# A change to a kernel

A Trainium2 kernel in Tile. Each change is traced through the code before it is run; then its result is given, and at the end why.

## The inputs

From the reference program:

~~~python
D_MODEL = 1024
BATCH = 1
SEQ = 1024
DEPTH = 2
CHUNK = 64
Q_BLOCK = 128
N_MIXERS = 2
N_HEADS = 16
HEAD_DIM = 64
D_ATT = N_HEADS * HEAD_DIM
SSM_GROUP = 16
D_SSM = D_MODEL
N_GROUPS = D_SSM // SSM_GROUP
STATE = 64
_FF_RAW = -(-8 * D_MODEL // 3)
D_FF = -(-_FF_RAW // 256) * 256
N_FOX = (DEPTH + 1) // 2
N_S5 = DEPTH // 2
EPS = 1e-6
DT_MIN = 1e-3
DT_MAX = 1e-1
kernel_name = 'hybrid_fox_s5_sandwich_trunk'
~~~

The reference program's inputs, by name, type and shape:

~~~text
x: float32 [1, 1024, 1024]
fox_w_in: float32 [1, 1024, 4112]
fox_b_f: float32 [1, 16]
fox_q_gain: float32 [1, 64]
fox_k_gain: float32 [1, 64]
fox_w_out: float32 [1, 1024, 1024]
s5_w_in: float32 [1, 1024, 1024]
s5_log_dt: float32 [1, 64]
s5_lam_re: float32 [1, 64, 64]
s5_lam_im: float32 [1, 64, 64]
s5_b_re: float32 [1, 64, 64, 16]
s5_b_im: float32 [1, 64, 64, 16]
s5_c_re: float32 [1, 64, 16, 64]
s5_c_im: float32 [1, 64, 16, 64]
s5_d: float32 [1, 1024]
s5_w_glu: float32 [1, 1024, 1024]
s5_w_out: float32 [1, 1024, 1024]
mix_pre_gain: float32 [2, 1024]
mix_post_gain: float32 [2, 1024]
ffn_pre_gain: float32 [2, 1024]
ffn_post_gain: float32 [2, 1024]
ffn_w_gate: float32 [2, 1024, 2816]
ffn_w_up: float32 [2, 1024, 2816]
ffn_w_down: float32 [2, 2816, 1024]
~~~

## The kernel

This version passes the check below. Parts that the changes do not touch are left out, as marked.

~~~python
import math
from contextlib import ExitStack
import concourse.bass as bass
import concourse.tile as tile
from concourse import mybir
from concourse.masks import make_identity
from concourse._compat import with_exitstack
F32 = mybir.dt.float32
F32R = mybir.dt.float32r
AF = mybir.ActivationFunctionType
ALU = mybir.AluOpType
P = 128
D = 1024
NT = 8
NH = 16
HD = 64
FF = 2816
NF = FF // P
EPS = 1e-6
NEG = -1e30
NPG = 35
LNEXP = 'natural_log_exp_and_others'
MAGIC = 1.5 * 2.0 ** 23
PROJ = (0, 1)
GP = 0
AX = 1.0
PTB = (2,)
PVB = (3,)
def f32(ap):
    return ap.bitcast(F32)
class Rings:
    def __init__(self, tc, pool, n):
        self.pool, self.n, self.uid, self.r = pool, n, 0, {}
    def set(self, **rings):
        for k, v in rings.items():
            self.r[k] = [list(v), 0]
    def __call__(self, ring, shape=(P, D), dt=F32):
        r = self.r[ring]
        pg = r[0][r[1] % len(r[0])]
        r[1] += 1
        self.uid += 1
        return self.pool.tile(list(shape), dt, tag=f"p{pg}", name=f"{ring}_{self.uid}")
def weave(*streams):
    st = [[g, 0.0, max(t, 1e-6)] for g, t in streams]
    while st:
        s = min(st, key=lambda e: e[1] / e[2])
        try:
            s[1] += next(s[0])
        except StopIteration:
            st.remove(s)
def run(g):
    for _ in g:
        pass
def chain(*gs):
    for g in gs:
        yield from g
class Trunk:
    def __init__(self, ctx, tc, A, out):
        self.tc, self.nc, self.A, self.out = tc, tc.nc, A, out
        nc = self.nc
        mk = lambda name, bufs, **k: ctx.enter_context(tc.tile_pool(name=name, bufs=bufs, **k))
        self.cst = mk("cst", 1)
        self.hp = mk("hp", 4)
        self.pp = mk("pp", 1)
        self.sm = mk("sm", 4)
        self.psS = mk("psS", 2, space=bass.MemoryType.PSUM)
        self.psb = mk("psb", 1, space=bass.MemoryType.PSUM)
        self.dr = mk("dr", 1, space=bass.MemoryType.DRAM)
        self.uid = 0
        self.R = Rings(tc, self.pp, NPG)
        self.R.set(raw=[0, 1, 2], wh=[3, 4], wl=[5, 6])
        self.B = {}
        c = self.cst
        self.ident = c.tile([P, P], F32, name="ident")
        make_identity(nc, self.ident)
        self.eps = c.tile([P, 1], F32, name="eps")
        nc.vector.memset(self.eps, EPS)
        self.one = c.tile([P, 1], F32, name="one")
        nc.vector.memset(self.one, 1.0)
        self.lsub, self.proj = nc.vector, PROJ
        self.W, self.loaded, self.cut, self.taken, self.done = [], [], [], 0, {None}
    def nm(self, s):
        self.uid += 1
        return f"{s}{self.uid}"
    def S(self, name, shape=(P, D)):
        return self.psS.tile(list(shape), F32, tag="S", name=self.nm(name))
    def pb(self, ring, shape=(P, 512)):
        r = self.B.setdefault(ring, [0])
        bank = ring[r[0] % len(ring)]
        r[0] += 1
        return self.psb.tile(list(shape), F32, tag=f"b{bank}", name=self.nm(f"b{bank}_"))
    def small(self, name, shape=(P, 1)):
        return self.sm.tile(list(shape), F32, tag=name, name=self.nm(name))
    def dram(self, name, shape):
        return self.dr.tile(list(shape), F32, tag=name, name=name)
    def bcast(self, v, n, parts=P):
        return bass.AP(tensor=v.tensor, offset=v.offset, ap=[[0, parts], [1, n]])
    def plan(self, *items):
        self.W += items
    def _load(self, i):
        if i < len(self.W) and i == len(self.loaded) and self.W[i][3] in self.done:
            src, shape = self.W[i][:2]
            raw = self.R("raw", shape)
            self.nc.sync.dma_start(raw, src)
            self.loaded.append(raw)
    def _cut(self, i):
        if i < len(self.W) and i == len(self.cut) and self.W[i][4] in self.done:
            self._load(i)
            src, shape, rings = self.W[i][:3]
            raw = self.loaded[i]
            if callable(rings):
                self.cut.append(rings(raw))
            else:
                h, l = self.R(rings[0], shape, F32R), self.R(rings[1], shape, F32R)
                self.split(h, l, raw)
                self.cut.append((h, l))
            self._load(i + 1)
            self._load(i + 2)
    def split(self, h, l, src):
        self.nc.scalar.copy(h, src)
        self.lsub.tensor_sub(l, src, f32(h))
    def take(self, ahead=1):
        i = self.taken
        self.taken += 1
        for j in range(i, i + 1 + ahead):
            self._cut(j)
        return self.cut[i]
    def cols(self, W, col):
        return (W[:, col:col + P].rearrange("(k p) n -> p k n", p=P), (P, 8, P), ("wh", "wl"), None, None)
    def rows(self, W, row, rings):
        return (W[row:row + P, :], (P, D), rings, None, None)
    def mm3(self, ps, lh, ll, rh, rl, start, stop):
        mm = self.nc.tensor.matmul
        mm(ps, lh, rh, start=start, stop=False)
        mm(ps, lh, rl, start=False, stop=False)
        mm(ps, ll, rh, start=False, stop=stop)
    def fm(self, ps, w, hT, half):
        wh, wl = w
        h, l = hT[half]
        for k in range(8):
            self.mm3(ps, wh[:, k, :], wl[:, k, :], h[:, k, :], l[:, k, :], k == 0, k == 7)
            if k % 4 == 3:
                yield 2.6
    def new_hT(self):
        return [tuple(self.hp.tile([P, 8, 512], F32R, tag="H", name=self.nm("hT")) for _ in range(2))
                for _ in range(2)]
    def rstd(self, src, junk, cuts=1, out=None):
        nc = self.nc
        V = nc.vector
        ss, n = self.small("ss"), D // cuts
        for i in range(cuts):
            s = slice(i * n, i * n + n)
            part = self.small("sp") if i else ss
            nc.scalar.activation(junk[:, s], src[:, s], AF.Square, accum_out=part)
            if i:
                V.tensor_add(ss, ss, part)
        rt = self.small("rt")
        self.sqrt = nc.scalar.activation(rt, ss, AF.Sqrt, bias=self.eps, scale=1.0 / D)
        v, t, rr = self.small("vv"), self.small("tt"), self.small("rr") if out is None else out
        V.tensor_scalar(v, ss, -0.5 / D, -0.5 * EPS, op0=ALU.mult, op1=ALU.add)
        V.reciprocal(rr, rt)
        V.scalar_tensor_tensor(t, rr, v, rr, op0=ALU.mult, op1=ALU.mult)
        V.scalar_tensor_tensor(rr, t, 1.5, rr, op0=ALU.add, op1=ALU.mult)
        return rr
    def norm(self, src, gain, out, pool=False):
        nc = self.nc
        rr = self.rstd(src, out)
        if pool:
            nc.gpsimd.tensor_mul(out, src, gain)
            self.poolop = nc.gpsimd.tensor_scalar(out, out, rr, 1.0, op0=ALU.mult, op1=ALU.mult)
        else:
            nc.vector.scalar_tensor_tensor(out, src, rr, gain, op0=ALU.mult, op1=ALU.mult)
    def to_fm(self, xn, hl, banks):
        nc = self.nc
        for k0 in (0, 4):
            ps = self.pb(banks, (P, 4, P))
            for k in range(4):
                nc.tensor.transpose(ps[:, k, :], xn[:, (k0 + k) * P:(k0 + k + 1) * P], self.ident)
            h, l = hl(k0)
            nc.scalar.copy(h, ps)
            nc.vector.tensor_sub(l, ps, f32(h))
    def hT_dst(self, hT, tb):
        h, l = hT[tb // 4]
        c = (tb % 4) * P
        return lambda k0: (h[:, k0:k0 + 4, c:c + P], l[:, k0:k0 + 4, c:c + P])
    def gain(self, ring, v):
        g = self.R(ring)
        self.nc.sync.dma_start(g, self.bcast(v, D))
        return g
    def fox_setup(self):
        nc, A, c = self.nc, self.A, self.cst
        self.bones = c.tile([P, P], F32R, name="bones")
        nc.vector.memset(f32(self.bones), 0.0)
        for i in range(2):
            nc.vector.memset(f32(self.bones[i * 64:i * 64 + 64, i * 64:i * 64 + 64]), 1.0)
        self.cmask = c.tile([P, P], F32, name="cmask")
        nc.gpsimd.memset(self.cmask, 0.0)
        nc.gpsimd.affine_select(out=self.cmask, in_=self.cmask, compare_op=ALU.is_ge, fill=NEG, base=0,
                                pattern=[[-1, P]], channel_multiplier=1)
        self.gcol = []
        for nm_, s in (("fox_q_gain", HD ** -0.5), ("fox_k_gain", 1.0)):
            t = c.tile([P, 1], F32, name=nm_ + "c")
            v = A[nm_]
            for i in range(2):
                nc.sync.dma_start(t[i * 64:i * 64 + 64, :],
                                  bass.AP(tensor=v.tensor, offset=v.offset, ap=[[1, HD], [1, 1]]))
            nc.vector.tensor_scalar_mul(t, t, -0.5 * s)
            self.gcol.append(t)
        self.bf = c.tile([NH, 1], F32, name="bf")
        v = A["fox_b_f"]
        nc.sync.dma_start(self.bf, bass.AP(tensor=v.tensor, offset=v.offset, ap=[[1, NH], [1, 1]]))
        self.wf = self.R("wf", (P, 8, 48), F32R)
        raw = self.R("wr", (P, 8, NH))
        nc.sync.dma_start(raw, A["fox_w_in"][0][:, 4 * D:4 * D + NH].rearrange("(k p) n -> p k n", p=P))
        nc.gpsimd.memset(f32(self.wf[:, :, NH:32]), 0.0)
        nc.gpsimd.tensor_copy(self.wf[:, :, 0:NH], raw)
        nc.gpsimd.tensor_sub(self.wf[:, :, 32:48], raw, f32(self.wf[:, :, 0:NH]))
        self.negc = self.dram("negc", [NH, D])
    def forget_logits(self, hT):
        nc, R = self.nc, self.R
        wfs = self.wf
        z, t1, ones = (R("fg", (NH, D)) for _ in range(3))
        nc.gpsimd.memset(ones, 1.0)
        for hf in range(2):
            ps = self.pb(self.proj)
            h, l = hT[hf]
            for k in range(8):
                if k == 7:
                    for k2 in range(8):
                        nc.tensor.matmul(ps[0:NH], wfs[:, k2, 0:NH], l[:, k2, :], start=False, stop=False)
                nc.tensor.matmul(ps[0:48], wfs[:, k, 0:48], h[:, k, :], start=(k == 0), stop=(k == 7))
            s = slice(hf * 512, hf * 512 + 512)
            nc.scalar.copy(t1[:, s], ps[32:48])
# ... lines 234 to 236 left out
    def forget_sum(self):
        nc = self.nc
        z, t1, ones = self.fgt
        nc.scalar.activation(t1, z, AF.Abs)
        nc.scalar.activation(t1, t1, AF.Exp, scale=-1.0)
        nc.scalar.activation(t1, t1, AF.Ln, bias=self.one[0:NH])
        nc.vector.tensor_scalar_mul(z, z, -1.0)
        nc.vector.scalar_tensor_tensor(t1, z, 0.0, t1, op0=ALU.max, op1=ALU.add)
        nc.vector.tensor_tensor_scan(z, ones, t1, 0.0, op0=ALU.mult, op1=ALU.add)
        nc.sync.dma_start(self.negc, z)
    def qk_proj(self, w, hT, hf, st):
        nc = self.nc
        if "p" not in st:
            st["p"] = [self.R(f"p{i}", dt=F32R) for i in st["pages"]]
        ps = self.pb(self.proj)
        yield from self.fm(ps, w, hT, hf)
        X, Y = st[hf] = self.R("pt", (P, 2, 512)), self.R("pt", (P, 2, 512), F32R)
        nc.scalar.activation(X[:, 0], ps, AF.Square)
        nc.vector.tensor_copy(X[:, 1], ps)
        nc.scalar.copy(Y[:, 0], X[:, 0])
        nc.vector.tensor_sub(Y[:, 1], X[:, 0], f32(Y[:, 0]))
    def qk_norm(self, which, hf, st):
        nc = self.nc
        X, Y = st[hf]
        p2 = self.pb(self.proj)
        nc.tensor.matmul(p2, self.bones, Y[:, 0], start=True, stop=False)
        nc.tensor.matmul(p2, self.bones, Y[:, 1], start=False, stop=True)
        t, qs, r = X[:, 0], X[:, 1], f32(Y[:, 0])
        nc.scalar.activation(Y[:, 0], p2, AF.Ln, bias=self.eps, scale=1.0 / HD)
# ... lines 266 to 281 left out
    def v_proj(self, w, hT, res, between):
# ... lines 283 to 286 left out
        def tr(hf):
            p2 = self.pb(self.proj, (P, 4, 2, HD))
            for i in range(4):
                tb = hf * 4 + i
                nc.tensor.transpose(p2[:, i].rearrange("p a b -> p (a b)"), vf[:, tb * P:tb * P + P], self.ident)
            nc.scalar.copy(vt[hf][:, :, :, 0:HD], p2)
            nc.vector.tensor_sub(vt[hf][:, :, :, HD:P], p2, f32(vt[hf][:, :, :, 0:HD]))
        for hf in range(2):
            ps = self.pb(self.proj)
            yield from self.fm(ps, w, hT, hf)
            nc.scalar.copy(vf[:, hf * 512:hf * 512 + 512], ps)
            if hf:
                tr(0)
                yield 0.5
            else:
                yield from between
        tr(1)
        yield 0.5
    def qkv(self, hT, res, hp):
        v = []
        q = dict(pages=[9, 11] if hp == 0 else self.qkp[0])
        k = dict(pages=[7, 8, 10] if hp == 0 else self.qkp[1])
        self.qkp = [q["pages"][0], k["pages"][0]], ([12, 13, 14] if hp == 0 else self.qkp[2]), [q["pages"][1]] + k["pages"][1:]
        if hp == 0:
            self.lsub = self.nc.gpsimd
            with self.tc.issue_after(self.poolop.ins):
                wq, wk = self.take(), self.take(0)
            self.lsub = self.nc.vector
            yield from self.qk_proj(wq, hT, 0, q)
# ... lines 316 to 318 left out
            self.proj = (0, 1, 2, 3)
            with self.tc.issue_after(self.sqrt.ins):
                self.nc.scalar.preload_act_table_set(LNEXP)
            self.forget_sum()
            yield from self.qk_norm(0, 0, q)
            yield from self.qk_proj(wk, hT, 1, k)
            wv = self.take()
            yield from self.qk_norm(1, 0, k)
            yield from self.qk_norm(0, 1, q)
        else:
            wk = self.take()
            yield from self.qk_proj(wk, hT, 0, k)
            yield from self.qk_proj(wk, hT, 1, k)
            wq = self.take()
            yield from self.qk_norm(1, 0, k)
            yield from self.qk_proj(wq, hT, 0, q)
            yield from self.qk_norm(1, 1, k)
            yield from self.qk_proj(wq, hT, 1, q)
            wv = self.take()
            yield from self.qk_norm(0, 0, q)
        last = self.qk_norm(0, 1, q) if hp else self.qk_norm(1, 1, k)
        yield from self.v_proj(wv, hT, v, last)
        res.update(q=q["p"], k=k["p"], v=v)
    def gate(self, hp, o, hT, og_d):
        nc = self.nc
        w = self.take()
        sg = self.R("pt")
        og = self.R("pt" if hp < 7 else "ogk", (P, 8, P))
        for hf in range(2):
            ps = self.pb(self.proj)
            yield from self.fm(ps, w, hT, hf)
            nc.scalar.copy(sg[:, hf * 512:hf * 512 + 512], ps)
        a = nc.scalar.activation(sg, sg, AF.Sigmoid)
        with self.tc.issue_after(a.ins):
            b = nc.scalar.preload_act_table_set(LNEXP)
        nc.vector.tensor_mul(og, o[hp].rearrange("p (a b) -> p b a", b=8), sg.rearrange("p (a b) -> p b a", b=8))
        if hp < 7:
            nc.sync.dma_start(og_d[hp * P:hp * P + P, :], og.rearrange("p a b -> p (a b)"))
        else:
            self.lastk = og
        self.done.add(f"og{hp}" if hp < 7 else "og")
    def attend(self, c, o):
        nc = self.nc
        units = [(h, qb) for h in range(NH) for qb in range(8)]
        An, pt, Pt, pv = {}, {}, {}, {}
        def load_bias(h):
            An[h] = self.R("An")
            nc.sync.dma_start(An[h], self.bcast(self.negc[h:h + 1, :], D))
        def scores(h, qb):
# ... lines 368 to 372 left out
            for c0 in range(0, nk, 512):
                c1 = min(c0 + 512, nk)
                nc.tensor.matmul(ps[:, c0:c1], q[:, qs], k[:, c0:c1], start=True, stop=False)
                nc.tensor.matmul(ps[:, c0:c1], q[r, qs], kl[r, c0:c1], start=False, stop=True)
            nc.vector.tensor_add(ps[:, qs], ps[:, qs], self.cmask)
            m, nm = self.small("mx"), self.small("nm")
# ... lines 379 to 386 left out
        def transposes(h, qb):
# ... lines 388 to 392 left out
            for g in range(0, qb + 1, 4):
                n = min(4, qb + 1 - g)
                p2 = self.pb(PTB, (P, 4, P))
                for i in range(n):
                    nc.tensor.transpose(p2[:, i], p[:, (g + i) * P:(g + i + 1) * P], self.ident)
                th, tl = pt[h, j][g // 4]
                dh, dl = th[:, 0:n, qq * P:qq * P + P], tl[:, 0:n, qq * P:qq * P + P]
                nc.scalar.copy(dh, p2[:, 0:n])
                nc.vector.tensor_sub(dl, p2[:, 0:n], f32(dh))
        def values(h, j):
# ... lines 403 to 406 left out
            if j % 2 == 0:
                pv[h] = self.pb(PVB)
            out = pv[h][:, (j % 2) * 256:(j % 2) * 256 + 256]
            last = 2 * j + 1
            seq = [(0, 0)] + [(kb, i) for kb in range(1, last + 1) for i in (0, 1)] + [(0, 1)]
            t = pt.pop((h, j))
            for n_, (kb, i) in enumerate(seq):
                lo = P if kb == last else 0
                nc.tensor.matmul(out[:, lo:], vt[kb // 4][:, kb % 4, h2, :], t[kb // 4][i][:, kb % 4, lo:],
                                 start=(n_ == 0), stop=(n_ == len(seq) - 1))
            if j % 2:
# ... lines 418 to 439 left out
    def fox(self, hT, og_d, begin, outr):
        c = [{} for _ in range(8)]
        o = [None] * 8
        weave((self.qkv(hT, c[0], 0), 11.0), (begin, 4.0))
        self.proj = PROJ
        self.R.set(pt=list(range(25, 29)))
        att = self.attend(c, o)
        held = [next(att)]
        def until(hp):
            while held and held[0][1] <= hp:
                yield held[0][0]
                held.clear()
                for x in att:
                    held.append(x)
                    break
        for hp in range(8):
            if hp == 7:
                a, f, b = self.qkp
                pages = f + [15, 16, 29, 33] + a + b + [17, 18, 19, 20]
                self.R.set(woh=pages[0::2], wol=pages[1::2], **outr)
            fill = [self.pre_out(4)] if hp == 7 else [self.qkv(hT, c[hp + 1], hp + 1)]
            if hp:
                fill.insert(GP, self.gate(hp - 1, o, hT, og_d))
            weave((until(hp), 28.5 * AX), (chain(*fill), 34.0 * (hp < 7) + 10.4 * (hp > 0)))
        run(self.gate(7, o, hT, og_d))
    def pre_out(self, n):
        self.wo_pre = []
        for _ in range(n):
            self.wo_pre.append(self.take())
            yield 2.0
    def out_proj(self, xload, gpost, gpre, x_d):
        nc, R = self.nc, self.R
        ws = self.wo_pre
        act = self.take()
        while len(ws) < 8:
            ws.append(self.take())
        hT = self.new_hT()
        g1, g2 = self.gain("gn", gpost), self.gain("gn", gpre)
        def after(tb, ps):
            x, y = R("x"), R("y")
            nc.sync.dma_start(x, xload(tb))
            self.norm(ps, g1, y)
            nc.vector.tensor_add(x, x, y)
            nc.sync.dma_start(x_d[:, tb, :], x)
            y = R("y")
            self.norm(x, g2, y)
            return y
        pend = []
        for tb in range(8):
            sh, sl = act if tb == 0 else self.take()
            ps = self.S("pso")
            for k in range(8):
# ... lines 492 to 500 left out
    def ffn_plan(self, i, sizes, extra=()):
        A = self.A
# ... lines 503 to 508 left out
        for fs in parts + [()]:
            for f in fs[:1]:
                self.plan(self.cols(Wg, f * P), self.cols(Wu, f * P))
            for f in prev:
                self.plan(self.rows(Wd, f * P, ("wdh", "wdl")))
            if not fs:
                self.plan(*extra)
            for f in fs[1:]:
# ... lines 517 to 519 left out
    def ffn(self, parts, hT, finish, beside=iter(()), extra=0):
        nc, R = self.nc, self.R
        m = [None] * 8
        def gu(f):
            wg = self.take()
            wu = self.take()
            pg, pu = self.S("pg"), self.S("pu")
            s = R("s")
            gh, gl = R("gh", dt=F32R), R("gl", dt=F32R)
            for hf in range(2):
                c = slice(hf * 512, hf * 512 + 512)
                run(self.fm(pg[:, c], wg, hT, hf))
                with self.tc.issue_after(self.sqrt.ins):
                    nc.scalar.activation(s[:, c], pg[:, c], AF.Silu)
                run(self.fm(pu[:, c], wu, hT, hf))
                nc.vector.tensor_mul(s[:, c], s[:, c], pu[:, c])
                nc.scalar.copy(gh[:, c], s[:, c])
                nc.vector.tensor_sub(gl[:, c], s[:, c], f32(gh[:, c]))
            return gh, gl
        def down(fs, g, pi):
            w = [self.take() for f in fs]
            n = len(fs)
            for tb in range(8):
# ... lines 543 to 545 left out
                for nh in range(2):
                    c = slice(nh * 512, nh * 512 + 512)
                    ps = self.pb((0, 1, 2, 3))
                    for j in range(n):
                        self.mm3(ps, g[j][0][:, t], g[j][1][:, t], w[j][0][:, c], w[j][1][:, c], j == 0, j == n - 1)
                    if pi == 0:
                        nc.scalar.copy(m[tb][:, c], ps)
                    else:
                        nc.vector.tensor_add(m[tb][:, c], m[tb][:, c], ps)
                if pi == len(parts) - 1:
                    finish(tb, m[tb])
                    if tb < extra:
                        self.take()
        prev = None
        for pi, fs in enumerate(parts):
            g = [gu(fs[0])]
            if prev is not None:
                down(*prev)
            next(beside, None)
            for f in fs[1:]:
                g.append(gu(f))
                next(beside, None)
            prev = (fs, g, pi)
        down(*prev)
    def exp(self, x, out, tmp):
        V = self.nc.vector
# ... lines 572 to 587 left out
    def s5_small(self):
        nc, A, c, R = self.nc, self.A, self.cst, self.R
        V = nc.vector
# ... lines 591 to 593 left out
        def tmp2():
            cnt[0] += 1
            return rw[:, cnt[0] - 1, 0:2]
        for i, k in enumerate(("s5_lam_re", "s5_lam_im")):
            nc.sync.dma_start(rw[:, i], A[k][0].rearrange("(a b) p -> a (b p)", b=2))
        dt = rw[:, 4, 64:66]
        nc.sync.dma_start(dt, A["s5_log_dt"][0].rearrange("(a b) -> a b", b=2))
        self.exp(dt, dt, tmp2)
        dtb = dt[:, :, None].to_broadcast([32, 2, HD])
        for i in range(2):
            V.tensor_mul(rw[:, 2 + i].rearrange("a (b p) -> a b p", b=2), rw[:, i].rearrange("a (b p) -> a b p", b=2), dtb)
        ps = self.pb((0, 1, 2, 3), (P, 4, 32))
        for i in range(4):
            nc.tensor.transpose(ps[:, i], rw[:, i], self.ident[0:32, 0:32])
        w = R("s5t1", (P, 32, 32))
        used = [0]
        def tmp():
            used[0] += 1
            return w[:, used[0] - 1]
        L = [tmp() for _ in range(4)]
# ... lines 614 to 621 left out
        m8 = self.m8 = c.tile([P, 32], F32, name="m8")
# ... lines 623 to 625 left out
        hpi = c.tile([P, 1], F32, name="hpi")
        V.memset(hpi, math.pi / 2)
        ang, n, r, sn, cs = (w[:, 8 + 3 * i:11 + 3 * i] for i in range(5))
        used[0] = 23
        for i, k in enumerate((1.0, 8.0, 128.0)):
            V.tensor_scalar_mul(ang[:, i], th, k)
        C1 = 6.28125
# ... lines 633 to 647 left out
        v = A["mix_pre_gain"][1]
        nc.sync.dma_start(self.g5, bass.AP(tensor=v.tensor, offset=v.offset, ap=[[1, P], [P, 8]]))
        R2 = R2[:, 0:512].rearrange("p (i n a) -> p i n a", i=2, n=8)
        for X in (pw, R1, R2):
# ... lines 652 to 659 left out
        def powers(X, top):
            n = 1
            while n < top:
                c_ = min(n, top - n)
                self.cmul(X[:, 0, n + 1:n + 1 + c_], X[:, 1, n + 1:n + 1 + c_], X[:, 0, 1:1 + c_], X[:, 1, 1:1 + c_],
                          X[:, 0, n:n + 1].to_broadcast([P, c_, 32]), X[:, 1, n:n + 1].to_broadcast([P, c_, 32]),
                          kk[:, 0, :c_], kk[:, 1, :c_])
                n += c_
# ... lines 668 to 670 left out
        z = self.z = c.tile([P, 2, 32], F32, name="z5")
# ... lines 672 to 684 left out
    def cmul(self, ore, oim, xr, xi, yr, yi, k1, k2):
        tt = self.nc.vector.tensor_tensor
        tt(k1, xr, yr, op=ALU.mult)
        tt(k2, xi, yi, op=ALU.mult)
        tt(ore, k1, k2, op=ALU.subtract)
        tt(k1, xr, yi, op=ALU.mult)
        tt(k2, xi, yr, op=ALU.mult)
        tt(oim, k1, k2, op=ALU.add)
    def s5_params(self):
        nc, A, R = self.nc, self.A, self.R
        for _ in range(4):
# ... lines 696 to 698 left out
        braw, kk = R("s5w0", (P, 2, 32, 16)), R("s5w1", (P, 2, 32, 16))
        for i, k in enumerate(("s5_b_re", "s5_b_im")):
            nc.sync.dma_start(braw[:, i], A[k][0].rearrange("(a b) p c -> (b p) a c", b=2))
        nc.vector.tensor_scalar_mul(braw[:, 1], braw[:, 1], -1.0)
        self.bb = R("bb", (P, 2, 32, 16))
        zr, zi = (self.z[:, i, :, None].to_broadcast([P, 32, 16]) for i in range(2))
        self.cmul(self.bb[:, 0], self.bb[:, 1], braw[:, 0], braw[:, 1], zr, zi, kk[:, 0], kk[:, 1])
        yield
        craw = [R(f"s5w{i}", (P, 8, 2, HD)) for i in range(2)]
        for i, k in enumerate(("s5_c_re", "s5_c_im")):
            for d in range(2):
                nc.sync.dma_start(craw[i][:, :, d], A[k][0].rearrange("(t g) c p -> (g c) t p", g=8))
        self.cc = R("cc", (P, 2, 32, 16))
        for i in range(2):
            ps = self.S("psC", (P, 8, P))
            for t in range(8):
                nc.tensor.transpose(ps[:, t], craw[i][:, t].rearrange("p d s -> p (d s)"), self.ident)
            for d in range(2):
                r = slice(d * 64, d * 64 + 64)
# ... lines 718 to 722 left out
        def finish(ch, bp):
            ps = self.S("psT", (P, 4, 2, P))
            for q in range(4):
                for i in range(2):
                    nc.tensor.transpose(ps[:, q, i], bp[:, i, q].rearrange("p j c -> p (j c)"), self.ident)
            T = R("s5w1", (P, D))
            nc.scalar.copy(T, ps.rearrange("p a b c -> p (a b c)"))
            nc.sync.dma_start(self.T_d[ch], T)
        bp = None
        for ch in range(8):
            if ch:
# ... lines 734 to 736 left out
            def e1(i):
                return self.R1[:, i, :, pr].rearrange("p n a -> p a n")[:, :, None, :].to_broadcast(sh)
            def e2(i):
                return self.R2[:, i, :, pr].rearrange("p n a -> p a n")[:, :, :, None].to_broadcast(sh)
            self.prod(G, rot[:, 0], e1(0), e2(0), e1(1), e2(1), ALU.subtract, k[:, 0])
            self.prod(G, rot[:, 1], e1(0), e2(1), e1(1), e2(0), ALU.add, k[:, 1])
# ... lines 743 to 750 left out
    def pwr(self, i, o, pr):
        return self.pw[:, i, o:o + 8, pr].rearrange("p n a -> p a n")[:, :, :, None].to_broadcast((P, 4, 8, 16))
    def coef(self, X, i, pr):
        return X[:, i, pr, None, :].to_broadcast((P, 4, 8, 16))
    def prod(self, eng, out, x1, y1, x2, y2, op, k):
        eng.tensor_tensor(out, x1, y1, op=ALU.mult)
        eng.tensor_tensor(k, x2, y2, op=ALU.mult)
        eng.tensor_tensor(out, out, k, op=op)
    def s5_tables(self, ch):
        nc, R = self.nc, self.R
        V, G = nc.vector, nc.gpsimd
# ... lines 762 to 764 left out
        nc.sync.dma_start(T.rearrange("p a b c -> p (a b c)"), self.T_d[ch])
        half = [slice(i * 64, i * 64 + 64) for i in range(2)]
        cp, kg = R("cp", (P, 4, 2, 8, 16)), R("kg", (P, 2, 4, 8, 16))
        for i, op in enumerate((ALU.add, ALU.subtract)):
            G.tensor_tensor(kg[:, 0], self.coef(self.cc, i, pr), self.pwr(0, 0, pr), op=ALU.mult)
            G.tensor_tensor(kg[:, 1], self.coef(self.cc, 1 - i, pr), self.pwr(1, 0, pr), op=ALU.mult)
            for gi in range(2):
                nc.scalar.copy(self.bs[half[i], :, gi], self.bb[half[gi], i, pr])
                G.tensor_tensor(cp[half[i], :, gi], kg[half[gi], 0], kg[half[gi], 1], op=op)
        cp = cp.rearrange("p q g t c -> p q g (t c)")
        self.tab[ch] = cp, T, rot
        yield 0.1
        dd = self.cst.tile([16, 8, 16], F32, tag="dd", name=self.nm("dd"))
        v = self.A["s5_d"][0]
        nc.sync.dma_start(dd.rearrange("p a b -> p (a b)"),
                          bass.AP(tensor=v.tensor, offset=v.offset + ch * P, ap=[[0, 16], [1, P]]))
        G.tensor_mul(dd, dd, self.ident[0:16, None, 0:16].to_broadcast([16, 8, 16]))
        KT = R("bp", (16, 4, 2, P))
        for gi in range(2):
            pk = self.pb((2, 3), (P, 4, P))
            for q in range(4):
                nc.tensor.matmul(pk[0:16, q], self.bs[:, q, gi], cp[:, q, gi], start=True, stop=True)
            nc.scalar.copy(KT[:, :, gi], pk[0:16])
        yield 1.7
        KT = KT.rearrange("p q g n -> p (q g) n")
        G.tensor_add(KT[:, :, 0:16], KT[:, :, 0:16], dd)
        if ch < 2:
            self.M.append(R("M", (P, 8, P)))
            G.memset(self.M[ch], 0.0)
        M = self.M[ch % 2]
        for j in range(8):
            s = 7 - j
            nc.sync.dma_start(M[j * 16:j * 16 + 16, :, s * 16:], KT[:, :, 0:P - s * 16])
        yield 0.1
    def s5_states(self, ch):
        nc, R = self.nc, self.R
        V = nc.vector
        cp, T, rot = self.tab[ch]
        cs, sn = rot[:, 0], rot[:, 1]
        ps = self.S("psu", (P, 8, P))
        for g in range(8):
            nc.tensor.transpose(ps[:, g], self.U[ch][:, g].rearrange("p j c -> p (j c)"), self.ident)
        u = R("u", (P, 8, P))
        nc.scalar.copy(u, ps)
        yield 0.9
        E = [self.pb((0, 1), (P, 4, P)) for _ in range(2)]
        for q in range(4):
            for gi in range(2):
                r = slice(gi * 64, gi * 64 + 64)
                for i in range(2):
                    nc.tensor.matmul(E[i][r, q], T[:, q, i, r], u[:, 2 * q + gi], start=True, stop=True)
        yield 3.4
        Z, k = R("Z", (P, 2, 4, P)), R("k", (P, 2, 4, P))
        V.tensor_mul(Z[:, 0], cs, E[0])
        V.tensor_mul(k[:, 0], sn, E[1])
        V.tensor_mul(Z[:, 1], cs, E[1])
        V.tensor_mul(k[:, 1], sn, E[0])
        V.tensor_add(Z[:, 0], Z[:, 0], k[:, 0])
        V.tensor_sub(Z[:, 1], Z[:, 1], k[:, 1])
        yield 0.1
        for i in range(2):
            for q in range(4):
                V.tensor_tensor_scan(k[:, i, q], self.m8[:, 4 * ch + q:4 * ch + q + 1].to_broadcast([P, P]), Z[:, i, q],
                                     0.0, op0=ALU.mult, op1=ALU.add)
        yield 0.1
        S = R("S5", (P, 4, 2, P))
        V.memset(S[:, :, :, 0:1], 0.0)
        a, b_ = slice(0, P - 1), slice(1, P)
        for i, op in enumerate((ALU.subtract, ALU.add)):
            V.tensor_mul(Z[:, 0, :, a], cs[:, :, a], k[:, i, :, a])
            V.tensor_mul(Z[:, 1, :, a], sn[:, :, a], k[:, 1 - i, :, a])
            for gi in range(2):
                r, r2 = slice(i * 64, i * 64 + 64), slice(gi * 64, gi * 64 + 64)
                V.tensor_tensor(S[r, :, gi, b_], Z[r2, 0, :, a], Z[r2, 1, :, a], op=op)
        self.st[ch] = u, S
        yield 0.1
    def s5_out(self, ch, yT):
        nc, R = self.nc, self.R
        cp, M = self.tab[ch][0], self.M[ch % 2]
        u, S = self.st[ch]
        Y = R("Y", (P, 8, P))
        for gi in range(2):
            py = self.pb((2, 3), (P, 4, P))
            for q in range(4):
                nc.tensor.matmul(py[:, q], u[:, 2 * q + gi], M[:, 2 * q + gi], start=True, stop=False)
                nc.tensor.matmul(py[:, q], S[:, q, gi], cp[:, q, gi], start=False, stop=True)
            nc.scalar.activation(Y.rearrange("p t (q g c) -> p g q t c", g=2, c=16)[:, gi],
                                 py.rearrange("p q (t c) -> p q t c", c=16), AF.Gelu_apprx_tanh)
            yield 2.6
        yield 0.1
        ps = self.S("psY", (P, 8, P))
        for t in range(8):
            nc.tensor.transpose(ps[:, t], Y[:, t], self.ident)
        for hf in range(2):
            h, l = yT[hf]
            src = ps[:, hf * 4:hf * 4 + 4].rearrange("p a b -> p (a b)")
            nc.scalar.copy(h[:, ch], src)
            nc.vector.tensor_sub(l[:, ch], src, f32(h[:, ch]))
        yield 0.9
    def s5_w_in_cut(self, k):
        def cut(raw):
            if k == 0:
                self.wi5 = self.new_hT()
            for hf in range(2):
                h, l = self.wi5[hf]
                s = raw[:, hf * 512:hf * 512 + 512]
                self.nc.scalar.copy(h[:, k], s)
                self.nc.gpsimd.tensor_sub(l[:, k], s, f32(h[:, k]))
        return cut
    def s5_in(self, tb, x, rr):
        nc = self.nc
        h, l = self.R("ih", (P, 8, P), F32R), self.R("il", (P, 8, P), F32R)
        for k0 in (0, 4):
            ps = self.pb((0, 1, 2, 3), (P, 4, P))
            for k in range(4):
                nc.tensor.transpose(ps[:, k], x[:, (k0 + k) * P:(k0 + k + 1) * P], self.ident)
            for k in range(4):
                g = self.g5[:, k0 + k:k0 + k + 1]
                nc.scalar.activation(h[:, k0 + k], ps[:, k], AF.Copy, scale=g)
            for k in range(4):
                g = self.g5[:, k0 + k:k0 + k + 1]
                nc.vector.scalar_tensor_tensor(l[:, k0 + k], ps[:, k], g, f32(h[:, k0 + k]), op0=ALU.mult,
                                               op1=ALU.subtract)
        pu = self.S("psU", (P, 2, 512))
        for hf in range(2):
            wh, wl = self.wi5[hf]
            for k in range(8):
                self.mm3(pu[:, hf], h[:, k], l[:, k], wh[:, k], wl[:, k], k == 0, k == 7)
            for c in range(4):
                u, p = self.U[4 * hf + c][:, :, 7 - tb], pu[:, hf, c * P:c * P + P].rearrange("p (g c) -> p g c", c=16)
                if c % 2:
                    nc.scalar.activation(u, p, AF.Copy, scale=rr)
                else:
                    nc.vector.tensor_scalar_mul(u, p, rr)
    def s5_mix(self):
        yT = self.new_hT()
        st = {0: self.s5_states(0), 1: self.s5_states(1)}
        ts = {ch: self.s5_tables(ch) for ch in range(2, 8)}
        def step(d, ch, n=1):
            for _ in range(n):
                if ch in d:
                    next(d[ch], None)
        step(ts, 2)
        step(st, 0, 8)
        step(st, 1, 2)
        for ch in range(8):
            if ch == 2:
                self.R.set(bp=[11, 32])
            out = self.s5_out(ch, yT)
            step(st, ch + 1)
            next(out)
            next(out)
            step(st, ch + 1)
            step(ts, ch + 2)
            step(ts, ch + 3)
            if ch + 2 < 8:
                st[ch + 2] = self.s5_states(ch + 2)
                step(st, ch + 2)
            if ch == 6:
                self.glu_start(yT)
            step(st, ch + 1)
            next(out, None)
            next(out, None)
            step(st, ch + 2)
            step(ts, ch + 2)
        return yT
    def glu_start(self, yT):
        self.R.set(wh=[4, 3], wl=[6, 5])
        w = self.take()
        self.glu0 = [(ps, self.fm(ps, w, yT, hf)) for hf, ps in enumerate((self.pb((0, 1)), self.pb((0, 1))))]
        for ps, g in self.glu0:
            next(g)
    def glu(self, yT, gs_d):
        nc, R = self.nc, self.R
        self.wo_pre = []
        for f in range(8):
            w = self.take() if f else None
            gt = R("gt" if f < 7 else "gtk")
            if f >= 1:
                self.wo_pre.append(self.take())
            for hf in range(2):
                s = slice(hf * 512, hf * 512 + 512)
                ps, g = (self.pb((0, 1, 2, 3)), None) if f else self.glu0[hf]
                run(g or self.fm(ps, w, yT, hf))
                sg = R("sg5", (P, 512))
                nc.scalar.activation(sg, ps, AF.Sigmoid)
                h, l = yT[hf]
                nc.vector.tensor_add(gt[:, s], f32(h[:, f]), f32(l[:, f]))
                nc.vector.tensor_mul(gt[:, s], gt[:, s], sg)
            if f < 7:
                nc.sync.dma_start(gs_d[f * P:f * P + P, :], gt)
                if f == 6:
                    self.done.add("gs6")
            else:
                self.lastk = gt.rearrange("p (a b) -> p a b", b=P)
        self.done.add("gs")
@with_exitstack
def trunk(ctx: ExitStack, tc: tile.TileContext, A, out):
    T = Trunk(ctx, tc, A, out)
    nc, R = T.nc, T.R
    rg = lambda a, b: list(range(a, b))
    Wi = A["fox_w_in"][0]
    og_d = T.dram("og_d", [D, D])
    gs_d = T.dram("gs_d", [D, D])
    x1_d, x2_d, x3_d = (T.dram(f"x{i}_d", [P, 8, D]) for i in (1, 2, 3))
    def wo(W, k):
        return T.rows(W, k * P, ("woh", "wol"))
    def act_plan(src, name):
        def cut(tb):
            def f(raw):
                h, l = R("wh", (P, 8, P), F32R), R("wl", (P, 8, P), F32R)
                T.split(h[:, 0:7], l[:, 0:7], raw)
                T.split(h[:, 7], l[:, 7], T.lastk[:, tb])
                return h, l
            return f
        return [(src[0:7 * P, tb * P:tb * P + P].rearrange("(k p) n -> p k n", p=P), (P, 7, P), cut(tb), name + "6",
                  name) for tb in range(8)]
    for hp in range(8):
        if hp == 0:
            T.plan(*(T.cols(Wi, j * D) for j in range(3)))
        it = [[T.cols(Wi, j * D + (hp + 1) * P) for j in (1, 0, 2)]] if hp < 7 else []
        if hp:
            it.insert(GP, [T.cols(Wi, 3 * D + (hp - 1) * P)])
        for x in it:
            T.plan(*x)
    act = act_plan(og_d, "og")
    wos = [wo(A["fox_w_out"][0], k) for k in range(8)]
    T.plan(*wos[:4], T.cols(Wi, 3 * D + 7 * P), act[0], *wos[4:], *act[1:])
    parts0 = T.ffn_plan(0, [2] * 11,
                        [T.rows(A["s5_w_in"][0], k * P, T.s5_w_in_cut(k)) for k in range(8)])
    for f in range(8):
        T.plan(T.cols(A["s5_w_glu"][0], f * P))
        if f >= 1:
            T.plan(wo(A["s5_w_out"][0], f - 1))
    act = act_plan(gs_d, "gs")
    T.plan(act[0], wo(A["s5_w_out"][0], 7), *act[1:])
    parts1 = T.ffn_plan(1, [2] * 9 + [4])
    OUTR = dict(woh=rg(7, 15), wol=rg(15, 23), x=[23, 24], y=[25, 26, 27], gn=[28, 29, 30])
    FFNR = dict(gh=rg(7, 10), gl=rg(10, 13), wdh=rg(13, 16), wdl=rg(16, 19), m=rg(19, 27), s=[27, 28])
    OUT0 = dict(x=[23, 24], y=[25, 26, 27],
                gn=[21, 22], ogk=[32])
    R.set(**FFNR)
    R.set(pw=[29], R1=[30], R2=[31], s5t0=[34], s5t1=[32], s5t2=[33], s5w0=[28], s5w1=[32], fx=[32, 4], fj=[28, 6], ih=[7, 10], il=[13, 16],
          U=[8, 9, 11, 12, 14, 15, 17, 18], bb=[34], cc=[33], kg=[28],
          cp=[21, 7, 2], T=[22, 13], M=[23, 16], rot=[24, 10], bp=[32], u=[25, 8], Z=[19], k=[20], S5=[26, 9], Y=[27],
          gt=[31, 32], sg5=[33], gtk=[34])
    R.set(**{f"p{i}": [i] for i in range(7, 15)}, vt=rg(15, 19), pth=rg(19, 22), ptl=rg(22, 25), pt=rg(25, 29) + [23, 24], An=[29, 30], Pt=[31, 32],
          o=[33, 34], x=[15, 16, 17, 18, 22, 13], y=[30, 12, 14], gn=[33], wf=[34], wr=[32], fg=[19, 20, 21])
    x0 = A["x"][0]
    hT = T.new_hT()
    g0 = []
    def first_norm(tbs, banks):
        for tb in tbs:
            T.norm(xs[tb], g0[0], ys[tb], tb % 2 == 1)
            T.to_fm(ys[tb], T.hT_dst(hT, tb), banks)
            yield 1.0
    xs, ys = {}, {}
    for tb in range(8):
        xs[tb], ys[tb] = R("x"), R("y")
        nc.sync.dma_start(xs[tb], x0[tb * P:tb * P + P, :])
        if tb == 0:
            g0.append(T.gain("gn", A["mix_pre_gain"][0]))
        if tb == 3:
            T._load(0)
            T._load(1)
    T.fox_setup()
    run(first_norm(range(0, 4), (0, 1, 2, 3)))
    T.fox(hT, og_d, first_norm(range(4, 8), (2, 3)), OUT0)
    xr = x0.rearrange("(p b) d -> p b d", b=8)
    hT = T.out_proj(lambda tb: xr[:, tb, :], A["mix_post_gain"][0], A["ffn_pre_gain"][0], x1_d)
# ... lines 1035 to 1038 left out
    def fin0(tb, m):
        if not gp:
            gp.append(T.gain("s", A["ffn_post_gain"][0]))
            R.set(wh=[3], wl=[5])
        x = R("fx")
        nc.sync.dma_start(x, x1_d[:, tb, :])
        rr = T.rstd(m, R("fj"))
        nc.vector.scalar_tensor_tensor(m, m, rr, gp[0], op0=ALU.mult, op1=ALU.mult)
        nc.vector.tensor_add(m, x, m)
        nc.sync.dma_start(x2_d[:, tb, :], m)
        ys.append((m, T.rstd(m, R("fj"), out=T.rr5[:, tb:tb + 1])))
# ... lines 1050 to 1054 left out
    for tb in range(8):
        T.s5_in(tb, *ys[tb])
        if tb in (5, 7):
            run(T.s5_tables(int(tb == 7 and 5 < 7)))
    yT = T.s5_mix()
    R.set(raw=[0, 1, 2], **OUTR)
    T.glu(yT, gs_d)
    hT = T.out_proj(lambda tb: x2_d[:, tb, :], A["mix_post_gain"][1], A["ffn_pre_gain"][1], x3_d)
    R.set(**FFNR)
    R.set(gh=[7, 8, 9, 29], gl=[10, 11, 12, 30], wdh=[13, 14, 15, 31], wdl=[16, 17, 18, 32])
    gp1 = []
    def fin1(tb, m):
        if not gp1:
            R.set(x=[3, 4], y=[5, 6], j=[0, 1])
            gp1.append(T.gain("s", A["ffn_post_gain"][1]))
        x, y = R("x"), R("y")
        nc.sync.dma_start(x, x3_d[:, tb, :])
        cuts = 2 if tb == 7 else 1
        n = D // cuts
        for i in range(0, D, n):
            (nc.gpsimd if tb < 6 else nc.vector).tensor_mul(y[:, i:i + n], m[:, i:i + n], gp1[0][:, i:i + n])
        rr = T.rstd(m, R("j"), cuts)
        for i in range(0, D, n):
# ... lines 1078 to 1081 left out
_INS = ['x', 'fox_w_in', 'fox_b_f', 'fox_q_gain', 'fox_k_gain', 'fox_w_out', 's5_w_in', 's5_log_dt', 's5_lam_re',
        's5_lam_im', 's5_b_re', 's5_b_im', 's5_c_re', 's5_c_im', 's5_d', 's5_w_glu', 's5_w_out', 'mix_pre_gain',
        'mix_post_gain', 'ffn_pre_gain', 'ffn_post_gain', 'ffn_w_gate', 'ffn_w_up', 'ffn_w_down']
_OUTS = [((1, 1024, 1024), 'float32')]
def kernel(**inputs):
# ... lines 1087 to 1093 left out
    for name in _INS:
        a = _np.ascontiguousarray(inputs[name])
        arrays[f"in_{name}_dram"] = a
        args[name] = nc.dram_tensor(f"in_{name}_dram", a.shape, _mybir.dt.from_np(a.dtype), kind="ExternalInput").ap()
    outs = []
    for i, (shape, dtype) in enumerate(_OUTS):
        dt = _mybir.dt.from_np(_np.dtype(dtype))
        outs.append(nc.dram_tensor(f"out_{i}_dram", shape, dt, kind="ExternalOutput").ap())
    with _tile.TileContext(nc) as tc:
        trunk(tc, args, outs[0])
    r = _run(nc, [arrays], core_ids=[0])
    return r.results[0]["out_0_dram"]
~~~

## The check

Each version is built for the chip and then run in the instruction-level simulator with its race detector on. The run must end, and the outputs must be finite and agree with the reference within bounds. A version can fail by a data race, a semaphore race, a deadlock, NaN or inf, wrong values, a read of memory that it has not written, or a refusal by the build. The simulator fills memory that was never written with NaN and refuses most reads of bytes that still belong to an earlier tile. Tile gives a tile its slot at its first write; tiles of one tag take their slots in the order in which the code first writes them, while other ready work may be reordered; a deadlock over slots is found when the kernel is built. The race detector takes semaphore waits and drains, with what follows from them, as order. Queue order serves between TensorE's matmuls and transposes, except in the row-tile case below; on another engine it does not order a compute instruction's write after an earlier compute instruction's read, whatever the distance. It also counts as data races, when nothing orders them, two engines on one PSUM bank and 32-partition quadrant, reads included; two matmuls from different row tiles of one tiling mode into one bank and quadrant; and two Pool instructions in which different Q7 cores both read or both write the same 16 partitions, the cores being counted from each operand's start partition. A wait on an engine's compute instruction covers its earlier compute instructions. Most reads of SBUF or PSUM bytes last written under another tensor's name are refused, padding included.

## Change 1, to the kernel above

~~~diff
--- before.py
+++ after.py
@@ -134,13 +134,13 @@
         mm(ps, lh, rh, start=start, stop=False)
         mm(ps, lh, rl, start=False, stop=False)
         mm(ps, ll, rh, start=False, stop=stop)
-    def fm(self, ps, w, hT, half):
+    def fm(self, ps, w, hT, half, step=4):
         wh, wl = w
         h, l = hT[half]
         for k in range(8):
             self.mm3(ps, wh[:, k, :], wl[:, k, :], h[:, k, :], l[:, k, :], k == 0, k == 7)
-            if k % 4 == 3:
-                yield 2.6
+            if k % step == step - 1:
+                yield 0.65 * step
     def new_hT(self):
         return [tuple(self.hp.tile([P, 8, 512], F32R, tag="H", name=self.nm("hT")) for _ in range(2))
                 for _ in range(2)]
@@ -854,7 +854,7 @@
         yield 0.1
         ps = self.S("psY", (P, 8, P))
         for t in range(8):
-            nc.tensor.transpose(ps[:, t], Y[:, t], self.ident)
+            self.ytr = nc.tensor.transpose(ps[:, t], Y[:, t], self.ident)
         for hf in range(2):
             h, l = yT[hf]
             src = ps[:, hf * 4:hf * 4 + 4].rearrange("p a b -> p (a b)")
@@ -912,6 +912,9 @@
                 self.R.set(bp=[11, 32])
             out = self.s5_out(ch, yT)
             step(st, ch + 1)
+            if ch == 7:
+                with self.tc.issue_after(self.ytr.ins):
+                    next(gl)
             next(out)
             next(out)
             step(st, ch + 1)
@@ -921,7 +924,8 @@
                 st[ch + 2] = self.s5_states(ch + 2)
                 step(st, ch + 2)
             if ch == 6:
-                self.glu_start(yT)
+                gl = self.glu_start(yT)
+                next(gl)
             step(st, ch + 1)
             next(out, None)
             next(out, None)
@@ -930,21 +934,31 @@
         return yT
     def glu_start(self, yT):
         self.R.set(wh=[4, 3], wl=[6, 5])
-        w = self.take()
-        self.glu0 = [(ps, self.fm(ps, w, yT, hf)) for hf, ps in enumerate((self.pb((0, 1)), self.pb((0, 1))))]
-        for ps, g in self.glu0:
+        self.glu0 = {}
+        def start(f, ps):
+            w = self.take(1 - f)
+            self.glu0[f] = [(p, self.fm(p, w, yT, hf, 2)) for hf, p in enumerate(ps)]
+            for _ in range(2):
+                for p, g in self.glu0[f]:
+                    next(g)
+        ps = self.S("pglu", (P, 2, 512))
+        start(0, [ps[:, 0], ps[:, 1]])
+        yield
+        for p, g in self.glu0[0]:
             next(g)
+        start(1, [self.pb((0, 1)) for _ in range(2)])
+        yield
     def glu(self, yT, gs_d):
         nc, R = self.nc, self.R
         self.wo_pre = []
         for f in range(8):
-            w = self.take() if f else None
+            w = self.take() if f not in self.glu0 else None
             gt = R("gt" if f < 7 else "gtk")
             if f >= 1:
                 self.wo_pre.append(self.take())
             for hf in range(2):
                 s = slice(hf * 512, hf * 512 + 512)
-                ps, g = (self.pb((0, 1, 2, 3)), None) if f else self.glu0[hf]
+                ps, g = self.glu0[f][hf] if f in self.glu0 else (self.pb((0, 1, 2, 3)), None)
                 run(g or self.fm(ps, w, yT, hf))
                 sg = R("sg5", (P, 512))
                 nc.scalar.activation(sg, ps, AF.Sigmoid)
~~~

### Trace

1. The diff, hunk by hunk.
   - `fm` gains `step=4`. It yields when `k % step == step - 1`, with value `0.65 * step`. The matmuls are unchanged.
   - `s5_out` stores each `psY` transpose in `self.ytr`.
   - `s5_mix`, ch 7: `next(gl)` under `issue_after(self.ytr.ins)`, placed before the first `next(out)`.
   - `s5_mix`, ch 6: `glu_start` is now a generator, advanced once.
   - `glu_start`: f=0 moves from banks b0/b1 to an `S` tile `pglu` of (P, 2, 512). f=1 is newly started on b0/b1. `self.glu0` becomes a dict.
   - `glu`: it skips `take()` and `pb` for every f in `self.glu0`.

2. `fm` with other callers. With step=4 the yields fall after k=3 and k=7, and 0.65*4 = 2.6, as before. With step=2 they fall after k=1, 3, 5, 7. The flags `k == 0, k == 7` do not depend on step, so each group still has one start and one stop. This hunk closes.

3. How far each generator runs.
   - First `next(gl)`, ch 6: `for _ in range(2)` over both halves does hf0 k0-1, hf1 k0-1, hf0 k2-3, hf1 k2-3.
   - Second, ch 7: one `next(g)` per half does k4-5 for f=0, then `start(1, ...)` does k0-3 for f=1.
   - In `glu`, `run(g or ...)` finishes f=0 with k6-7 and f=1 with k4-7.
   A suspended generator is truthy, so the `w = None` fallback is never evaluated for f=0 or 1.

4. Is any `yT` column read before its writer in the code? `s5_out` yields 2.6, 2.6, 0.1 and, after the `psY` copies, 0.9. Four `next(out)` calls per ch therefore write `h[:, ch]` and `l[:, ch]` by the end of trip ch. At ch 6 `glu_start` comes before the third `next(out)`, so columns 0-5 exist and 0-3 are read. At ch 7, columns 0-6 exist; f=0 reads 4 and 5, f=1 reads 0-3. Columns 6 and 7 are read only in `glu`, after `s5_mix`. Every read follows its writer, so Tile sees each as a true dependency.

5. Weights. The plan is glu0, glu1, wo0, glu2, wo1, glu3, and so on. `take(1 - f)` for f=0 is `take(1)`: it returns glu0 and makes sure glu1 is cut. For f=1, `take(0)` calls `_cut` on glu1 alone, where `i == len(self.cut)` is already false, so nothing is emitted and glu1 is returned. In `glu`, f=1 takes only wo0; f=2 takes glu2 and wo1; f=7 takes glu7 and wo6. `out_proj` then takes `act[0]` and wo7. The sequence matches the plan.

6. Pages of the weights. `fin0` sets `wh=[3], wl=[5]`, and `glu_start` sets `wh=[4, 3], wl=[6, 5]`. If the last s5_w_in take cut glu0 ahead (that call's `extra` is in left-out lines), glu0 sits on p3/p5 and glu1 on p4/p6; otherwise the two are swapped. Either way they are on different pages and glu2 reuses glu0's. Could glu2 overwrite glu0 while still needed? glu2 is cut by f=1's wo0 take (`ahead=1`), after f=0's k6-7 are emitted. glu3 reuses glu1's page and is cut by the wo1 take in f=2, after f=1 is complete. Both overwrites trail the last reader in code order. Loads ahead also stay at the same count: cutting through glu1 loads through glu2 before `R.set(raw=[0, 1, 2], ...)`.

7. PSUM space. `psS` is two slots of 4 KiB, four banks; `psb` has b0-b3, four banks; eight in total. `pglu` is 2*512*4 = 4096 bytes, the same slot size as (P, D). No bank is added.

8. Does holding `pglu` starve the `S` tag? First writes in code order near the end: psu(7) at ch 5 (via `st[ch + 2]`), psY(5), pglu at ch 6, psY(6), psY(7), then `pso` in `out_proj`.
   - pglu and psY(6) take the slots of psu(7) and psY(5). Those are released by the copy to `u` and by the copy/sub into `yT`, neither of which needs anything from the GLU.
   - psY(7) takes the slot psY(6) leaves, needing only ch 6's `yT` copies.
   - pglu is released by the f=0 sigmoid. That needs k6-7, hence psY(6) and psY(7), neither of which needs pglu's slot.
   - `pso` comes after both.
   states(7) has already written its `psu`, and no ch 8 state exists. One free slot is enough, so there is no cycle.

9. Banks b0/b1. The last earlier user printed is `E` of states(7), emitted at ch 6 in the first `step(st, 7)` and read by `V.tensor_mul` in the next one. f=1's tiles first write at ch 7. Two consecutive `pb((0, 1))` calls always give distinct banks. `py(7)` uses b2/b3. In `glu`, f>=2 reaches b0/b1 after the f=1 sigmoids in code order. The `(0, 1, 2, 3)` ring now advances two fewer times; that shifts which bank comes next, but each takeover still waits for the old tile's release.

10. Accumulation groups. Four groups are open together: pglu[:, 0], pglu[:, 1], b0 and b1. The Trainium skill's PSUM page says a start clears the bits of the whole 2 KiB bank on the quadrants written, and that two groups open at once in one bank and quadrant cannot both use a start. Each half of `pglu` is exactly 2 KiB, so the four groups lie in four banks. `psY` and `py` transposes and matmuls write other banks. No partial sum loses its bits.

11. PSUM collisions. In `glu` f=0, the sigmoid of hf0 may run while TensorE finishes hf1. These are the two halves of one tensor, in separate banks, so that pair does not meet. For f=1 it is b0 against b1. All fm matmuls use K=128 and M=128, so no different row tiles are involved.

12. The `issue_after` edge. At ch 7 `self.ytr` is the last transpose of psY(6), set by ch 6's fourth `next(out)`; psY(7) has not been traced. The edge holds the f=0 k4-5 and f=1 k0-3 matmuls behind it on TensorE. Could psY(6) wait on any of them? It needs Y(6), from `py(6)` and the Gelu, plus a slot from step 8. The only GLU instruction ahead of it in tag order is pglu's first write, traced at ch 6 outside the block. That write needs column 0 and glu0's weights. The edge is acyclic. `take(0)` inside the block emits nothing.

13. Operands and names. `ps[:, 0]` is a [P, 512] slice of the same kind as `pu[:, hf]` in `s5_in`; ScalarE reads PSUM legally. `gl` is bound at ch 6 before its use at ch 7. `ps, g = self.glu0[f][hf] if f in self.glu0 else (..., None)` unpacks a two-tuple either way. `gt`, `sg5` and the `wo` pages keep their order per tag.

14. Weighing. No suspicion led to a fault. The riskiest new access is `pglu` occupying one of the two `S` slots from ch 6 until the f=0 sigmoid. It closes because only psY(6) and psY(7) follow within `s5_mix`, and each is drained by its own `nc.scalar.copy(h[:, ch], src)` and `tensor_sub`. The left-out lines of `trunk` hide the raw pages in force, but the number and order of loads do not change. The forecast is that the version passes.

Verdict before the run: it passes the check (chance of passing: 91 in 100).

### Result

The version passed the check.

## Why change 1 passed

A near version deadlocked:

~~~text
DeadlockException: Deadlock detected!
Tile x_1238_15524 (needed by I-15526, InstDMACopy from kernel.py::480) is waiting for a slot of tag 'p23' of pool 'pp' (bufs=1); all of that tag's slots are held by x_1226_15322.
Tile x_1244_15625 (needed by I-15627, InstDMACopy from kernel.py::480) is waiting for a slot of tag 'p24' of pool 'pp' (bufs=1); all of that tag's slots are held by x_1232_15423.
Tile woh_1173_14890 (needed by I-14892, InstTensorCopy from kernel.py::120) is waiting for a slot of tag 'p8' of pool 'pp' (bufs=1); all of that tag's slots are held by wol_1152_14693.
[cut]
~~~

From that version to this one:

~~~diff
--- before.py
+++ after.py
@@ -937,5 +937,5 @@
         self.glu0 = {}
         def start(f, ps):
-            w = self.take()
+            w = self.take(1 - f)
             self.glu0[f] = [(p, self.fm(p, w, yT, hf, 2)) for hf, p in enumerate(ps)]
             for _ in range(2):
~~~

The risky place is the second weight fetch in `glu_start`, which runs inside `s5_mix`, before `R.set(raw=[0, 1, 2], **OUTR)`. The plan runs glu0, glu1, wo0, glu2. In the near version `self.take()` for f=1 also cuts wo0 there, while `woh`/`wol` still hold the rings set in `fox`.

Following `self.qkp` through the eight `qkv` calls gives `f` = [11, 8, 10] at hp 7. The 16 pages make two rings of 8, and eight `wos` have used each once. Both counters are back at the start, so wo0 lands on p11 (high) and p8 (low).

OUTR then restarts `woh` at 7: wo1 takes p7 and wo2 asks for p8. That fits "`woh_1173_14890` ... waiting for a slot of tag 'p8' ... held by `wol_1152_14693`". The second is likely wo0's low half, which `ws` keeps for `out_proj`, and `out_proj` also needs wo2. The p23/p24 waits likely follow from this.

In the passing version `self.take(1 - f)` gives `take(0)`, which only reaches glu1, already cut. wo0 is cut by the f=1 take in `glu`, after OUTR, on p7 and p15; wo1 to wo7 follow on distinct pages. The rule, from the code: a tile's page comes from the ring in force when it is cut.

On a chip. No chip run of this version is shown, and a pass in the simulator leaves that open.

The trace in hindsight. Step 5 decided it: at `take(0)` "nothing is emitted", and wo0 is first taken in `glu`. It checked the sequence, but no step asked which `woh`/`wol` ring is in force at that moment, the very thing the near version breaks. The trace's riskiest place, the `S` slots, was a different one.

Step 9 is false: "emitted at ch 6 in the first `step(st, 7)`". `E` of states(7) is emitted by the last `step(st, ch + 2)` of ch 5; ch 6's first step emits the `tensor_mul` reads. Its conclusion stands.

Step 6 left open which of p3 and p4 holds glu0, since left-out lines decide it. The pass settles for the simulator the slot and `issue_after` doubts of steps 8 and 12.

To carry over. When a prefetched weight fetch moves earlier, run its look-ahead by hand and check that every tile it cuts, not just the one returned, still comes after the `R.set` meant to choose its pages.
